# Reordering of the prompt-attention tiles, a new clock-driven schedule for the paged decode steps, and a split of the key transposes into two separately signalled halves

A Trainium2 kernel in raw Bass, reviewed for correctness before it was run.

## The reference

~~~python
import math, functools
import jax, jax.numpy as jnp
from jax import lax
import numpy as np
D_MODEL = 1024
BATCH = 1
SEQ = 1024
DEPTH = 1
DEC_BATCH = 8
DEC_SEQ = 4
PAST_LEN = 2048
PAGE_SIZE = 128
D_MIX = D_MODEL
D_A = D_MIX // 2
D_B = D_MIX - D_A
H_A = 4
DV_A = D_A // H_A
DK_A = DV_A // 2
H_B = 4
DH_B = D_B // H_B
CONV_W = 4
CHUNK = 64
Q_BLOCK = 128
PLE_DIM = 256
EPS = 1e-6
D_IN = 4 * D_A + 3 * D_B
SPLITS = [D_A, 2 * D_A, 3 * D_A, 4 * D_A, 4 * D_A + D_B, 4 * D_A + 2 * D_B]
kernel_name = "hymba_diffattn_mlstm_step"
def rmsnorm(x, g):
    xf = x.astype(jnp.float32)
    y = xf * lax.rsqrt(jnp.mean(xf * xf, axis=-1, keepdims=True) + EPS)
    return (y * g.astype(jnp.float32)).astype(x.dtype)
def headwise_rmsnorm(x, g):
    return rmsnorm(x, g.reshape(x.shape[-2:]))
def diff_attend(q, k, v, q_pos, k_pos, lam):
    s = jnp.einsum('bqhmd,bkhmd->bhmqk', q.astype(jnp.float32), k.astype(jnp.float32)) * (DK_A ** -0.5)
    mask = k_pos[None, :] <= q_pos[:, None]
    p = jax.nn.softmax(jnp.where(mask, s, -jnp.inf), axis=-1)
    w = p[:, :, 0] - lam * p[:, :, 1]
    return jnp.einsum('bhqk,bkhd->bqhd', w, v.astype(jnp.float32))
def attend_prompt(q, k, v, lam):
    B, S = q.shape[:2]
    nb = S // Q_BLOCK
    qb = q.reshape(B, nb, Q_BLOCK, H_A, 2, DK_A).swapaxes(0, 1)
    q_pos = jnp.arange(S).reshape(nb, Q_BLOCK)
    k_pos = jnp.arange(S)
    out = lax.map(lambda t: diff_attend(t[0], k, v, t[1], k_pos, lam), (qb, q_pos))
    return out.swapaxes(0, 1).reshape(B, S, H_A, DV_A)
def attend_paged(q, k, v, lam, cache_k, cache_v, page_table):
    DB, T = q.shape[:2]
    P = page_table.shape[1] * PAGE_SIZE
    pk = cache_k[page_table].reshape(DB, P, H_A, 2, DK_A)
    pv = cache_v[page_table].reshape(DB, P, H_A, DV_A)
    k_all = jnp.concatenate([pk, k.astype(pk.dtype)], axis=1)
    v_all = jnp.concatenate([pv, v.astype(pv.dtype)], axis=1)
    q_pos = P + jnp.arange(T)
    k_pos = jnp.arange(P + T)
    return diff_attend(q, k_all, v_all, q_pos, k_pos, lam)
def causal_conv(xb, buf, w, b):
    S = xb.shape[1]
    xpad = jnp.concatenate([buf.astype(xb.dtype), xb], axis=1)
    out = b + sum(xpad[:, j:j + S] * w[j] for j in range(CONV_W))
    return out, xpad[:, -(CONV_W - 1):]
def mlstm_scan(q, k, v, ig, lf, C0, n0, m0):
    B, S, H, DH = q.shape
    L = math.gcd(S, CHUNK)
    nc = S // L
    f32 = jnp.float32
    def chunks4(a):
        return a.astype(f32).reshape(B, nc, L, H, DH).transpose(1, 0, 3, 2, 4)
    def chunks3(a):
        return a.astype(f32).reshape(B, nc, L, H).transpose(1, 0, 3, 2)
    tril = jnp.tril(jnp.ones((L, L), dtype=bool))
    def step(carry, xs):
        C, n, m = carry
        qc, kc, vc, ic, fc = xs
        b = jnp.cumsum(fc, axis=-1)
        Dm = jnp.where(tril, b[..., :, None] - b[..., None, :] + ic[..., None, :], -jnp.inf)
        inter = b + m[..., None]
        m_t = jnp.maximum(inter, jnp.max(Dm, axis=-1))
        wD = jnp.exp(Dm - m_t[..., None])
        w_in = jnp.exp(inter - m_t)
        sqk = jnp.einsum('bhtd,bhsd->bhts', qc, kc) * wD
        num = w_in[..., None] * jnp.einsum('bhtd,bhde->bhte', qc, C) + jnp.einsum('bhts,bhse->bhte', sqk, vc)
        den = w_in * jnp.einsum('bhtd,bhd->bht', qc, n) + jnp.sum(sqk, axis=-1)
        h = num / jnp.maximum(jnp.abs(den), jnp.exp(-m_t))[..., None]
        bL = b[..., -1]
        g = bL[..., None] - b + ic
        m_new = jnp.maximum(bL + m, jnp.max(g, axis=-1))
        decay = jnp.exp(bL + m - m_new)
        wg = jnp.exp(g - m_new[..., None])
        C_new = decay[..., None, None] * C + jnp.einsum('bhs,bhsd,bhse->bhde', wg, kc, vc)
        n_new = decay[..., None] * n + jnp.einsum('bhs,bhsd->bhd', wg, kc)
        return (C_new, n_new, m_new), h
    carry0 = (C0.astype(f32), n0.astype(f32), m0.astype(f32))
    (C1, n1, m1), h = lax.scan(step, carry0, (chunks4(q), chunks4(k), chunks4(v), chunks3(ig), chunks3(lf)))
    h = h.transpose(1, 0, 3, 2, 4).reshape(B, S, H, DH)
    return h, C1, n1, m1
def hybrid_layer(x, p, attend, conv_buf, C0, n0, m0, lam_init, w):
    B, S, _ = x.shape
    h = rmsnorm(x, w['pre_g'])
    u = h @ w['w_in']
    qa, ka, va, za, xb, ob, zb = jnp.split(u, SPLITS, axis=-1)
    q = qa.reshape(B, S, H_A, 2, DK_A)
    k = ka.reshape(B, S, H_A, 2, DK_A)
    v = va.reshape(B, S, H_A, DV_A)
    f32 = jnp.float32
    lam = (jnp.exp(jnp.sum(w['lq1'].astype(f32) * w['lk1'].astype(f32)))
           - jnp.exp(jnp.sum(w['lq2'].astype(f32) * w['lk2'].astype(f32))) + lam_init)
    a = attend(q, k, v, lam)
    a = headwise_rmsnorm(a, w['attn_g']) * (1.0 - lam_init)
    a = a.reshape(B, S, D_A).astype(x.dtype) * jax.nn.silu(za)
    xc, new_buf = causal_conv(xb, conv_buf, w['conv_w'], w['conv_b'])
    xch = jax.nn.silu(xc).reshape(B, S, H_B, DH_B)
    qb = jnp.einsum('bshd,hde->bshe', xch, w['wq_b'])
    kb = jnp.einsum('bshd,hde->bshe', xch, w['wk_b']) * (DH_B ** -0.5)
    vb = jnp.einsum('bshd,hde->bshe', xb.reshape(B, S, H_B, DH_B), w['wv_b'])
    gates = jnp.concatenate([qb, kb, vb], axis=-1).reshape(B, S, 3 * D_B) @ w['w_if'] + w['b_if']
    ig = gates[..., :H_B].astype(f32)
    lf = jax.nn.log_sigmoid(gates[..., H_B:].astype(f32))
    hb, C1, n1, m1 = mlstm_scan(qb, kb, vb, ig, lf, C0, n0, m0)
    hb = hb * jax.nn.sigmoid(ob.reshape(B, S, H_B, DH_B).astype(f32))
    hb = headwise_rmsnorm(hb, w['mlstm_g']) + w['mlstm_skip'].reshape(H_B, DH_B) * xch
    bo = hb.reshape(B, S, D_B).astype(x.dtype) * jax.nn.silu(zb)
    y = jnp.concatenate([a, bo], axis=-1) @ w['w_out']
    x = x + rmsnorm(y, w['post_g'])
    gate = jax.nn.sigmoid(x @ w['ple_gate'])
    x = x + rmsnorm(gate * (p.astype(x.dtype) @ w['ple_w']), w['ple_g'])
    return x, (k.reshape(B, S, H_A, 2 * DK_A), v, new_buf, C1, n1, m1)
def setup_inputs(seed: int = 0) -> dict:
    key = jax.random.key(seed)
    ks = jax.random.split(key, 40)
    f32 = jnp.float32
    def nrm(k, shape, scale):
        return jax.random.normal(k, shape, f32) * scale
    n_pages = PAST_LEN // PAGE_SIZE
    n_used = DEC_BATCH * n_pages
    n_pool = n_used + n_used // 4
    page_table = jax.random.permutation(ks[0], n_pool)[:n_used].reshape(DEC_BATCH, n_pages).astype(jnp.int32)
    f_bias = jnp.broadcast_to(jnp.linspace(3.0, 6.0, H_B), (DEPTH, H_B)) + nrm(ks[1], (DEPTH, H_B), 0.1)
    i_bias = nrm(ks[2], (DEPTH, H_B), 0.1)
    return {
        'x_prompt': nrm(ks[3], (BATCH, SEQ, D_MODEL), 1.0),
        'x_sample': nrm(ks[4], (DEC_BATCH, DEC_SEQ, D_MODEL), 1.0),
        'cache_k': nrm(ks[5], (DEPTH, n_pool, PAGE_SIZE, H_A, 2 * DK_A), 1.0),
        'cache_v': nrm(ks[6], (DEPTH, n_pool, PAGE_SIZE, H_A, DV_A), 1.0),
        'state_conv': nrm(ks[7], (DEPTH, DEC_BATCH, CONV_W - 1, D_B), 1.0),
        'state_C': nrm(ks[8], (DEPTH, DEC_BATCH, H_B, DH_B, DH_B), DH_B ** -0.5),
        'state_n': nrm(ks[9], (DEPTH, DEC_BATCH, H_B, DH_B), 1.0),
        'state_m': nrm(ks[10], (DEPTH, DEC_BATCH, H_B), 1.0),
        'page_table': page_table,
        'p_prompt': nrm(ks[11], (DEPTH, BATCH, SEQ, PLE_DIM), 1.0),
        'p_sample': nrm(ks[12], (DEPTH, DEC_BATCH, DEC_SEQ, PLE_DIM), 1.0),
        'norm_pre_g': 1.0 + nrm(ks[13], (DEPTH, D_MODEL), 0.05),
        'norm_post_g': 1.0 + nrm(ks[14], (DEPTH, D_MODEL), 0.05),
        'w_in': nrm(ks[15], (DEPTH, D_MODEL, D_IN), D_MODEL ** -0.5),
        'lam_q1': nrm(ks[16], (DEPTH, DK_A), 0.1),
        'lam_k1': nrm(ks[17], (DEPTH, DK_A), 0.1),
        'lam_q2': nrm(ks[18], (DEPTH, DK_A), 0.1),
        'lam_k2': nrm(ks[19], (DEPTH, DK_A), 0.1),
        'attn_norm_g': 1.0 + nrm(ks[20], (DEPTH, D_A), 0.05),
        'conv_w': nrm(ks[21], (DEPTH, CONV_W, D_B), CONV_W ** -0.5),
        'conv_b': nrm(ks[22], (DEPTH, D_B), 0.02),
        'w_q_b': nrm(ks[23], (DEPTH, H_B, DH_B, DH_B), DH_B ** -0.5),
        'w_k_b': nrm(ks[24], (DEPTH, H_B, DH_B, DH_B), DH_B ** -0.5),
        'w_v_b': nrm(ks[25], (DEPTH, H_B, DH_B, DH_B), DH_B ** -0.5),
        'w_if': nrm(ks[26], (DEPTH, 3 * D_B, 2 * H_B), 0.3 * (3 * D_B) ** -0.5),
        'b_if': jnp.concatenate([i_bias, f_bias], axis=-1),
        'mlstm_norm_g': 1.0 + nrm(ks[27], (DEPTH, D_B), 0.05),
        'mlstm_skip': 1.0 + nrm(ks[28], (DEPTH, D_B), 0.05),
        'w_out': nrm(ks[29], (DEPTH, D_MIX, D_MODEL), D_MIX ** -0.5),
        'ple_w': nrm(ks[30], (DEPTH, PLE_DIM, D_MODEL), PLE_DIM ** -0.5),
        'ple_gate_w': nrm(ks[31], (DEPTH, D_MODEL, D_MODEL), D_MODEL ** -0.5),
        'ple_norm_g': 1.0 + nrm(ks[32], (DEPTH, D_MODEL), 0.05),
    }
def reference(x_prompt, x_sample, cache_k, cache_v, state_conv, state_C, state_n, state_m, page_table,
              p_prompt, p_sample, norm_pre_g, norm_post_g, w_in, lam_q1, lam_k1, lam_q2, lam_k2,
              attn_norm_g, conv_w, conv_b, w_q_b, w_k_b, w_v_b, w_if, b_if, mlstm_norm_g, mlstm_skip,
              w_out, ple_w, ple_gate_w, ple_norm_g):
    B = x_prompt.shape[0]
    xp, xs = x_prompt, x_sample
    outs_p, outs_s = [], []
    for l in range(DEPTH):
        w = {'pre_g': norm_pre_g[l], 'post_g': norm_post_g[l], 'w_in': w_in[l],
             'lq1': lam_q1[l], 'lk1': lam_k1[l], 'lq2': lam_q2[l], 'lk2': lam_k2[l],
             'attn_g': attn_norm_g[l], 'conv_w': conv_w[l], 'conv_b': conv_b[l],
             'wq_b': w_q_b[l], 'wk_b': w_k_b[l], 'wv_b': w_v_b[l], 'w_if': w_if[l], 'b_if': b_if[l],
             'mlstm_g': mlstm_norm_g[l], 'mlstm_skip': mlstm_skip[l], 'w_out': w_out[l],
             'ple_w': ple_w[l], 'ple_gate': ple_gate_w[l], 'ple_g': ple_norm_g[l]}
        lam_init = 0.8 - 0.6 * math.exp(-0.3 * l)
        conv0 = jnp.zeros((B, CONV_W - 1, D_B), xp.dtype)
        C0 = jnp.zeros((B, H_B, DH_B, DH_B), jnp.float32)
        n0 = jnp.zeros((B, H_B, DH_B), jnp.float32)
        m0 = jnp.zeros((B, H_B), jnp.float32)
        xp, st_p = hybrid_layer(xp, p_prompt[l], attend_prompt, conv0, C0, n0, m0, lam_init, w)
        attend_sample = functools.partial(attend_paged, cache_k=cache_k[l], cache_v=cache_v[l], page_table=page_table)
        xs, st_s = hybrid_layer(xs, p_sample[l], attend_sample, state_conv[l], state_C[l], state_n[l], state_m[l], lam_init, w)
        outs_p.append(st_p)
        outs_s.append(st_s)
    kp, vp, cp, Cp, np_, mp = [jnp.stack([o[i] for o in outs_p]) for i in range(6)]
    ks_, vs_, cs_, Cs_, ns_, ms_ = [jnp.stack([o[i] for o in outs_s]) for i in range(6)]
    return (xp, xs, kp, vp, cp, Cp, np_, mp, ks_, vs_, cs_, Cs_, ns_, ms_)
_drawn_inputs = setup_inputs
def setup_inputs(seed=0):
    import zlib
    import numpy as np
    out = dict(_drawn_inputs(seed))
    spreads = {}
    factors = {}
    for name, (base, spread) in spreads.items():
        noise = np.random.default_rng([zlib.crc32(name.encode()), seed]).standard_normal(out[name].shape)
        drawn = base * np.exp(spread * noise) if base else spread * noise
        out[name] = __import__('jax').numpy.asarray(drawn.astype(out[name].dtype))
    for name, factor in factors.items():
        out[name] = (out[name] * factor).astype(out[name].dtype)
    return out
~~~

## The kernel before

This version passed the check below.

Parts that the change does not touch are left out, as marked.

~~~python
import concourse.bass as bass
from concourse import mybir
from contextlib import ExitStack
F32 = mybir.dt.float32
F32R = mybir.dt.float32r
I32 = mybir.dt.int32
BF16 = mybir.dt.bfloat16
ALU = mybir.AluOpType
ACT = mybir.ActivationFunctionType
AX = mybir.AxisListType
P = 128
D = 1024
H = 4
DH = 128
SEQ = 1024
NSEQ, STEPS = 8, 4
SMP = NSEQ * STEPS
TOK = SEQ + SMP
KC = D // P
NT = 28
CH = SEQ // P
PAGE = 128
PAGES = 16
PAST = PAGE * PAGES
POOL = 160
GP = 2
GROUPS = PAGES // GP
PLE = 256
EPS = 1e-6
NEG = -1e30
LOWEST = -3.4e38
LAM_INIT = 0.8 - 0.6
KSCALE = DH ** -0.5
QSCALE = 64 ** -0.5
PARAMS = 11
QA, KA, VA, ZA, XB, OB, ZB = (4 * n for n in range(7))
HALF = SEQ // 2
FIRST = HALF + SMP
PIECE = FIRST // 2
ORDER = [first + n for first in (XB, OB, ZB, QA, KA, VA, ZA) for n in range(4)]
PIECES = 4 * NT
EVENTS = 3 * NT
WEIGHTS = 2 * NT
WEIGHTS_DONE = [2 * w + 2 if w < NT else NT + w + 1 for w in range(WEIGHTS)]
XT = [(t * P, P) for t in range(CH)] + [(SEQ, SMP)]
HEAD = [0, 1, 2, 3, 8, 4, 5, 6, 7]
def bc(ap, n):
    return ap.rearrange("p (h o) -> p h o", o=1).broadcast_to([ap.shape[0], ap.shape[1], n])
def lead(ap, n):
    return ap.rearrange("p (o t) -> p o t", o=1).broadcast_to([ap.shape[0], n, ap.shape[1]])
FILLS = [(1, 0, 2, 1, 1, 1, 1)] + 3 * [(1, 1, 2, 1, 1, 1, 1)] + [(1, 0, 3, 3, 2, 2, 2), (1, 1, 3, 1, 1, 1, 2),
                                                               (1, 1, 3, 1, 1, 1, 2), (1, 1, 3, 1, 1, 2, 2)]
CONV_SAMPLE = 4 * H
CONV_FIRST = CONV_SAMPLE + 4 * H
CONV_SECOND = CONV_FIRST + 4 * H + 3 * H
UNITS = CH * H
PART = 512
PARTS = [-(-(CH - u // H) * P // PART) for u in range(UNITS)]
PARTS_BEFORE = [sum(PARTS[:u]) for u in range(UNITS + 1)]
BATCHES, PACK = 2, 4
KEY_STEPS = NSEQ * GROUPS
IN_BATCH = PACK * GROUPS
EXP_STEP = (IN_BATCH + 1, KEY_STEPS + 1)
COEF_STEP = (IN_BATCH + 6, KEY_STEPS + 8)
VALUE_STEP = [(IN_BATCH + 5, KEY_STEPS + 7)[m // IN_BATCH] + m % IN_BATCH for m in range(KEY_STEPS)]
AO_STEP = tuple(VALUE_STEP[IN_BATCH * (b + 1) - 1] + 1 for b in range(BATCHES))
NEW = PAGES // 4
TURNS = [(0, NEW), (0, 0), (0, 1), (0, 2), (0, 3), (1, 0), (1, NEW), (1, 1), (1, 2), (1, 3)]
TURN_STEP = {(b, t): (IN_BATCH + 4, KEY_STEPS + 5)[b] + (8 * t if t < NEW else b) for b, t in TURNS}
MERGE_STEP = AO_STEP[1] + 1
STEPS_OF_DECODE = MERGE_STEP + 3
VALUES_AT = {n: m for m, n in enumerate(VALUE_STEP)}
TURNS_AT = {n: [bt for bt in TURNS if TURN_STEP[bt] == n] for n in range(STEPS_OF_DECODE)}
FIRST_VALUES = [20 + 3 * q for q in range(4)]
PHASES = 4
BUSY_UNITS = UNITS + 2
COST = [1.75 * (n < KEY_STEPS) + 0.65 * (n in VALUES_AT) + 0.45 * len(TURNS_AT[n]) for n in range(AO_STEP[1])]
SHARES = 2 * [0.0] + 6 * [2.5] + [4.4 / PHASES for _ in range(BUSY_UNITS * PHASES)] + 2 * PHASES * [0.0]
POSITIONS = len(SHARES)
DECODED = []
for pos in range(POSITIONS):
    reached = sum(SHARES[:pos + 1]) / sum(SHARES) * sum(COST) + 0.01
    DECODED.append(sum(sum(COST[:n + 1]) <= reached for n in range(len(COST)))
                   + min(4, max(0, (pos + 1 - CH - BUSY_UNITS * PHASES) // 2)))
def tile_of(u):
    return CH - 1 - u // H
def key_step(m):
    b, r = divmod(m, IN_BATCH)
    return b, r // PACK, r % PACK
def scored(m):
    return m + 1 + m // IN_BATCH
def stored(b, g):
    return (GROUPS + 1) * b + g + 1
def turned(b, t):
    return TURNS.index((b, t)) + 1
def program(nc, io):
    ctx = ExitStack()
    with ctx:
        def sb(name, shape, dt=F32):
            return ctx.enter_context(nc.sbuf_tensor(name, shape, dt))
        def sem(name):
            return ctx.enter_context(nc.semaphore(name))
        ps = ctx.enter_context(nc.psum_tensor("ps", [P, 8, 512], F32))
# ... lines 104 to 130 left out
        U1 = sb("U1", [P, NT, HALF])
        def tok(tile, t0, n, rows=slice(0, P)):
            if t0 >= SEQ:
                return U0[rows, tile, HALF + t0 - SEQ:HALF + t0 - SEQ + n]
# ... lines 135 to 149 left out
        GT = place("GT", [P, P])
# ... lines 151 to 216 left out
        S = [None, place("S1", [P, PAST + SMP])]
# ... lines 218 to 238 left out
        AO = place("AO", [P, BATCHES, DH])
# ... lines 240 to 255 left out
        def rtok(tile, t0, n):
            if t0 >= SEQ:
                return r0[:, tile, HALF + t0 - SEQ:HALF + t0 - SEQ + n]
            return r0[:, tile, t0:t0 + n] if t0 < HALF else r1[:, tile, t0 - HALF:t0 - HALF + n]
        rows = [place(f"rows{n}", [P, D], offset=u0_base + VA * FIRST * 4 + n * D * 4) for n in range(2)]
        rows.append(place("rows2", [P, D], offset=u1_base + VA * HALF * 4))
        gpost = place("gpost", [P, D], offset=u1_base + VA * HALF * 4 + D * 4)
        half_k = KC // 2
        wgate = [place("wgate0", [P, half_k, D], offset=u0_base + XB * FIRST * 4),
                 place("wgate1", [P, half_k, D], offset=u1_base + XB * HALF * 4)]
        wgate_lo = [place("wgate_lo0", [P, half_k, D], F32R, offset=u0_base + XB * FIRST * 4),
                    place("wgate_lo1", [P, half_k, D], F32R, offset=u1_base + XB * HALF * 4)]
        wout_lo = place("wout_lo", [P, KC, D], F32R, offset=weights_in)
        wout_k = [wout[:, k, :] for k in range(KC)]
        wout_lo_k = [wout_lo[:, k, :] for k in range(KC)]
        wgate_k = [wgate[k // half_k][:, k % half_k, :] for k in range(KC)]
        wgate_lo_k = [wgate_lo[k // half_k][:, k % half_k, :] for k in range(KC)]
        names = """masks_ready gpre_in sumsq_ready rstd_ready h_ready hT_ready hhi_ready hlo_ready whi_ready wlo_ready
            piece_done u_stored gated ag_ready iota_ready lam_sum wqkv_in ptab_in cs_in conv_step silu_ready
            zero_ready q8_ready s_gate_step s_gate_exp s_kwm s_cu s_C s_h_gated
            s_bo_t pT_ready pT_act proj_ready qk_stored v_stored k_used v_used kT_act kT_dve
            scores_ready s_stored negmax_ready p_ready coef_ready ao_ready ao_step
            gates_ready kvtok_ready sqk_ready gate_step gate_exp rows_exp GT_ready
            AB_ready gt_stored kw_ready arg_ready E_ready W_ready inter_ready intra_ready nd_scaled
            nd_ready cu_ready C_done obT_ready h_gated sq_ready hrs_ready hn_ready hTr_ready
            bo_t bo_done xsk_ready kt_ready vt_ready kt_stored vt_stored out_v_prompt score_pair
            row_min pexp w_done wT_ready wT_stored pv_ready psq prs on_ready onT_ready a_done wgate_in
            y_ready y_x prow_T prow_stored pw_ready x1T_ready gate_ready gate_sig t_done out_ready
            params_in out_sample out_state mean_ready w_step soft_step hist_in row_sq row_rs
            row_step plew_in gpost_in den_sq w_hi w_lo cat_hi cat_lo x1T_hi x1T_lo""".split()
        s = {n: sem(n) for n in names}
        once = {"pe": """vecT_ready hist_ready nT_ready weights_T folded s_q_proj s_k_proj s_v_proj s_gates s_kvtok s_sqk s_GT
            s_AB s_inter s_intra s_obT s_nrow s_hT state_ready krow_ready vrow_ready xbrow_ready last3_ready as_T_ready as_T2""",
                "act": """lam_exp vec_ready hist_stored n_stored qkT_stored wqk_stored s_q_stored s_k_stored s_vaug
            s_E s_nd_scaled s_sq s_nout state_stored krow_stored vrow_stored xbrow_stored last3_stored as_norm as_n2""",
                "dve": """lam_ready wvT_stored wg_stored xpad_new s_kw s_arg s_W s_nd s_hn s_bo as_done""",
                "pool": """ident_ready s_rs mask_w_zero mask_w_ready as_hrs"""}
        signal, done = {}, {}
        for engine, steps in once.items():
            steps_done = sem(f"{engine}_once")
            for n, name in enumerate(steps.split()):
                signal[name], done[name] = (steps_done, 1), (steps_done, n + 1)
        x_in = [sem("x_in0"), sem("x_in1")]
# ... lines 299 to 317 left out
        def _(sp):
# ... lines 319 to 389 left out
            def key_pages(n):
# ... lines 391 to 393 left out
                if n >= 4:
                    sp.wait_ge(s["k_used"], n - 3)
                for k in range(GP):
                    sp.dma_start(Kr[:, GP * (n % 4) + k, :],
# ... lines 398 to 402 left out
            for pos in range(POSITIONS):
# ... lines 404 to 411 left out
                if pos == CH - 1:
# ... lines 413 to 427 left out
                    put("gpost_in", gpost[:, :], io["norm_post_g"][0:1, :].broadcast_to([P, D]))
            sp.wait_ge(s["pT_ready"], turned(0, 3))
            sp.wait_ge(s["scores_ready"], scored(KEY_STEPS - 1) + 1)
            out_w = io["w_out"][0].rearrange("(k p) n -> p k n", p=P)
            for n in range(4):
# ... lines 433 to 458 left out
            for q in range(18):
# ... lines 460 to 466 left out
                if 3 <= q + 2 < 18:
                    load_rows(q + 2)
            sp.wait_ge(s["out_sample"], 16 * (NSEQ + 6))
            sp.wait_ge(s["out_state"], 48)
            for n in range(2):
# ... lines 472 to 476 left out
        def _(pool):
# ... lines 478 to 501 left out
            nc.gpsimd.iota(iot[:, 4:8], pattern=[[1, STEPS]], base=1, channel_multiplier=0).then_inc(s["iota_ready"], 1)
            nc.gpsimd.iota(iot[:, 8:12], pattern=[[8, PACK]], base=0, channel_multiplier=0).then_inc(s["iota_ready"], 1)
            pool.wait_ge(s["zero_ready"], 4 + 5)
            nc.gpsimd.affine_select(out=mask_t[:, :], in_=mask_t[:, :], compare_op=ALU.is_ge, fill=NEG, base=0,
# ... lines 506 to 579 left out
            def value_pages(q):
# ... lines 581 to 583 left out
                if q >= 4:
                    pool.wait_ge(s["v_used"], q - 3)
                for k in range(GP):
                    nc.gpsimd.dma_start(Vr[:, GP * (q % 4) + k, :],
# ... lines 588 to 614 left out
        def _(act):
# ... lines 616 to 636 left out
            def evict(e):
                act.wait_ge(s["piece_done"], e + 1)
                if e == 2 * NT - 8:
                    act.wait_ge(s["out_sample"], 16 * 3)
                    act.wait_ge(s["s_cu"], NSEQ)
                if e == 2 * NT:
# ... lines 643 to 654 left out
            def gate_tiles(tile, hf, fn):
                U = (U0, U1)[hf]
# ... lines 657 to 751 left out
            def chunk(i):
                hf = i // H
                before_turn, before_gates, before_rows, before_inter, before_intra, before_turn_ob, after = FILLS[i]
                qbT, gat, G, E, nd = (b[hf] for b in (qbT_, gat_, G_, E_, nd_))
                act.wait_ge(s["proj_ready"], 2 * i + 1)
                copy(qbT[:, :, :], ps[:, 5, :].rearrange("p (h t) -> p h t", h=H), "qk_stored")
                fill(before_turn)
# ... lines 759 to 806 left out
            act.wait_ge(*done["state_ready"])
            for b in range(2):
                last = nc.scalar.activation(Caug[:, 2 * b:2 * b + 2, :].rearrange("p h d -> p (h d)"), ps[:, 6 + b, 0:258], ACT.Copy,
                                            scale=KSCALE)
            last.then_inc(*signal["state_stored"])
            act.wait_ge(*done["krow_ready"])
            copy(kS[:, :], ps[0:SMP, 4, :], "krow_stored")
            act.wait_ge(*done["vrow_ready"])
            copy(vS[:, :], ps[0:SMP, 5, :], "vrow_stored")
            act.wait_ge(*done["xbrow_ready"])
            copy(xbS[:, :], ps[0:SMP, 6, :], "xbrow_stored")
            act.wait_ge(*done["last3_ready"])
            copy(xbP[:, :], ps[0:3, 7, :], "last3_stored")
            def turn_out(b, t):
                act.wait_ge(s["pT_ready"], turned(b, t))
                if b:
                    act.wait_ge(s["v_used"], 8 * t + 8 if t < NEW else 1)
                if t < NEW:
                    copy(pT[:, 4 * t:4 * t + 4, :], ps[:, 2, :].rearrange("p (k r) -> p k r", k=4), "pT_act")
                else:
                    copy(pT[0:SMP, PAGES, :], ps[0:SMP, 3, 0:P], "pT_act")
            def decode(n):
                if n < KEY_STEPS:
                    act.wait_ge(s["k_used"], n + 1)
                    if n >= 2:
                        act.wait_ge(s["scores_ready"], scored(n - 2))
                    copy(kTs[:, n % 2, 0:2, :], ps[:, 0, :].rearrange("p (h k) -> p h k", h=2), "kT_act")
                if n in EXP_STEP:
                    b = EXP_STEP.index(n)
                    act.wait_ge(s["negmax_ready"], b + 1)
                    nc.scalar.activation(S[b][:, :], S[b][:, :], ACT.Exp, bias=negmax_s, accum_out=den_s[:, b:b + 1]
                                         ).then_inc(s["p_ready"], 1)
                for b, t in TURNS_AT[n]:
                    turn_out(b, t)
                if n == MERGE_STEP:
                    act.wait_ge(*done["as_T_ready"])
                    nc.scalar.activation(S[1][:, 0:P], ps[:, 0, 0:P], ACT.Square, scale=DH ** -0.5, accum_out=ss4[:, 0:1]
                                         ).then_inc(*signal["as_norm"])
                if n == MERGE_STEP + 1:
                    act.wait_ge(*done["as_hrs"])
                    copy(S[1][:, P:2 * P], ps[:, 0, 0:P], "as_n2", scale=rs4[:, 0:1])
            def keys_out(t):
                act.wait_ge(s["kt_ready"], t + 1)
                copy(ktok[:, t, :], ps[:, 4 + t % 2, :], "kt_stored")
                if t == 2:
                    gate_tiles(ZA, 0, ACT.Silu)
                if t == 3:
                    gate_tiles(ZA, 1, ACT.Silu)
                    nc.scalar.preload_act_table_set("natural_log_exp_and_others")
            def head_exp(u):
# ... lines 857 to 871 left out
            def heads_square(i):
                act.wait_ge(s["pv_ready"], H * (i + 1))
                if i == 0:
                    act.wait_ge(s["out_sample"], 16 * (NSEQ + 6))
                if i >= 2:
                    act.wait_ge(s["onT_ready"], i - 1)
# ... lines 878 to 900 left out
            def cat_part(j):
                t0, n = XT[j]
                nc.scalar.activation(rtok(slice(0, H), t0, n), tok(slice(ZA, ZA + H), t0, n), ACT.Copy)
                nc.scalar.activation(rtok(slice(H, 2 * H), t0, n), tok(slice(ZB, ZB + H), t0, n), ACT.Copy).then_inc(s["cat_hi"], 1)
            def x1_part(j):
                t0, n = XT[j]
# ... lines 907 to 951 left out
        def _(dve):
# ... lines 953 to 1161 left out
            def divide(n, nd, step, first, nd_sem, nd_count, ob_sem, ob_count, bank):
                dve.wait_ge(nd_sem, nd_count)
                nc.vector.scalar_tensor_tensor(out=rd4[0:n, :], in0=nd[0:n, :, DH], scalar=-1.0, in1=GT[0:n, 96:100],
                                               op0=ALU.mult, op1=ALU.max).then_inc(step, 1)
                dve.wait_ge(step, first + 1)
                nc.vector.tensor_tensor(rd4[0:n, :], rd4[0:n, :], nd[0:n, :, DH], ALU.max).then_inc(step, 1)
                dve.wait_ge(step, first + 2)
                nc.vector.reciprocal(rd4[0:n, :], rd4[0:n, :]).then_inc(step, 1)
# ... lines 1170 to 1177 left out
            for h in range(H):
                nc.vector.tensor_scalar(xchS[:, h, :], xchS[:, h, :], skip[:, h:h + 1], None, ALU.mult
                                        ).then_inc(s["s_bo_t"], 1)
            conv_first(15, 16)
            fill()
# ... lines 1183 to 1186 left out
            dve.wait_ge(*done["s_hT"])
            dve.wait_ge(s["s_bo_t"], H)
            for h in range(H):
                nc.vector.scalar_tensor_tensor(out=boS[:, h * SMP:(h + 1) * SMP], in0=ps[:, 7, h * SMP:(h + 1) * SMP],
                                               scalar=mlstm_g[:, h:h + 1], in1=xchS[:, h, :],
                                               op0=ALU.mult, op1=ALU.add).then_inc(s["s_bo_t"], 1)
            fill()
            dve.wait_ge(s["s_bo_t"], 2 * H)
            dve.wait_ge(s["gated"], 2)
            z = tok(slice(ZB, ZB + H), SEQ, SMP)
# ... lines 1197 to 1213 left out
            def chunk(i):
# ... lines 1215 to 1217 left out
                def gstep(ins):
                    ins.then_inc(s["gate_step"], 1)
                dve.wait_ge(s["proj_ready"], 2 * i + 2)
                if i >= 1:
                    dve.wait_ge(s["cu_ready"], i)
                if i == H:
                    dve.wait_ge(s["zero_ready"], 18 + 3)
                nc.vector.tensor_copy(vaug[:, :, 0:DH], ps[:, 6, :].rearrange("p (h d) -> p h d", h=H)).then_inc(s["v_stored"], 1)
                fill(before_turn)
                if i % H:
# ... lines 1228 to 1314 left out
            dve.wait_ge(s["u_stored"], EVENTS)
            def scores_out(b, g):
                k = GP * PAGE
                dve.wait_ge(s["scores_ready"], scored(IN_BATCH * b + PACK * g + PACK - 1) + (g == GROUPS - 1))
                if b and g == 0:
                    dve.wait_ge(s["negmax_ready"], b)
                nc.vector.tensor_scalar(S[b][:, g * k:(g + 1) * k], ps[:, 2, 0:k], 1.0, LOWEST,
                                        ALU.mult, ALU.max, accum_out=gmax[:, g:g + 1]).then_inc(s["s_stored"], 1)
                if g == GROUPS - 1:
                    new = S[b][:, PAST:PAST + SMP]
                    nc.vector.tensor_tensor(new, ps[:, 2, 384:384 + SMP], mask_pack[:, 16 - 16 * b:48 - 16 * b], ALU.add
                                            ).then_inc(s["s_stored"], 1)
                    dve.wait_ge(s["s_stored"], stored(b, GROUPS))
                    nc.vector.tensor_reduce(gmax[:, GROUPS:GROUPS + 1], new, AX.X, ALU.max).then_inc(s["soft_step"], 1)
                    dve.wait_ge(s["soft_step"], 3 * b + 1)
                    if b:
                        dve.wait_ge(s["p_ready"], b)
                    nc.vector.tensor_reduce(negmax_s, gmax[:, :], AX.X, ALU.max, negate=True).then_inc(s["negmax_ready"], 1)
            def own_coefficients(b):
                den = coef_s[:, b:b + 1]
# ... lines 1335 to 1338 left out
                dve.wait_ge(s["soft_step"], 3 * b + 3)
                nc.vector.tensor_scalar(coef[:, PACK * b:PACK * b + PACK], rowmask, den, None, ALU.mult
                                        ).then_inc(s["coef_ready"], 1)
            def own_values(b):
                dve.wait_ge(s["v_used"], IN_BATCH * (b + 1))
                dve.wait_ge(s["coef_ready"], b + 1)
                for j in range(PACK):
                    out, own = ps[:, 3, j * DH:(j + 1) * DH], coef[:, PACK * b + j:PACK * b + j + 1]
                    if j == 0:
                        ins = nc.vector.tensor_scalar(AO[:, b, :], out, own, None, ALU.mult)
                    else:
                        dve.wait_ge(s["ao_step"], 3 * b + j)
                        ins = nc.vector.scalar_tensor_tensor(out=AO[:, b, :], in0=out, scalar=own, in1=AO[:, b, :],
                                                             op0=ALU.mult, op1=ALU.add)
                    ins.then_inc(s["ao_ready" if j == PACK - 1 else "ao_step"], 1)
            def decode(n):
                if 1 <= n <= KEY_STEPS and n % PACK == 0:
                    b, g, j = key_step(n - 1)
                    scores_out(b, g)
                if n < KEY_STEPS:
                    dve.wait_ge(s["k_used"], n + 1)
                    if n >= 2:
                        dve.wait_ge(s["scores_ready"], scored(n - 2))
                    nc.vector.tensor_copy(kTs[:, n % 2, 2:4, :], ps[:, 1, :].rearrange("p (h k) -> p h k", h=2)
                                          ).then_inc(s["kT_dve"], 1)
                if n in COEF_STEP:
                    own_coefficients(COEF_STEP.index(n))
                if n in AO_STEP:
                    own_values(AO_STEP.index(n))
                if n == STEPS_OF_DECODE - 1:
                    dve.wait_ge(*done["as_T2"])
                    z = tok(slice(ZA, ZA + H), SEQ, SMP)
                    dve.wait_ge(s["gated"], 5)
                    nc.vector.tensor_tensor(z, z, ps[:, 1, 0:P].rearrange("p (h t) -> p h t", h=H), ALU.mult
                                            ).then_inc(*signal["as_done"])
            def values_out(t):
                dve.wait_ge(s["vt_ready"], t + 1)
                nc.vector.tensor_copy(vtok[:, t, :], ps[:, 6 + t % 2, :]).then_inc(s["vt_stored"], 1)
            def head_rows(u, c):
                n, slot = (tile_of(u) + 1) * P, u % (2 * H)
                pair = PARTS_BEFORE[u] + c
                first, k = part_of(u, c)
# ... lines 1381 to 1385 left out
                for m in range(2):
                    last = c == PARTS[u] - 1
                    least = st[:, slot, m:m + 1] if last else st[:, slot, 6 + m:7 + m]
                    if c:
                        dve.wait_ge(s["row_min"], 2 * pair - 1 + m)
                    if not last:
                        nc.vector.tensor_scalar(pp[:, u % 2, m, first:first + k], score_part(m, k), -QSCALE, -LOWEST,
                                                ALU.mult, ALU.min, accum_out=least).then_inc(s["row_min"], 1)
                    else:
                        nc.vector.tensor_tensor_reduce(pp[:, u % 2, m, first:first + k], score_part(m, k),
                                                       mask_w[:, PART - k:PART], -QSCALE,
                                                       st[:, slot, 6 + m:7 + m] if c else -LOWEST, ALU.add, ALU.min, least
                                                       ).then_inc(s["row_min"], 1)
            def head_weights(u):
                n, slot = (tile_of(u) + 1) * P, u % (2 * H)
                ratio = st[:, slot, 4:5]
                dve.wait_ge(s["pexp"], 2 * u + 2)
                nc.vector.reciprocal(ratio, st[:, slot, 3:4]).then_inc(s["w_step"], 1)
                dve.wait_ge(s["w_step"], 2 * u + 1)
                nc.vector.tensor_scalar(ratio, st[:, slot, 2:3], ratio, neg_lam, ALU.mult, ALU.mult).then_inc(s["w_step"], 1)
                dve.wait_ge(s["w_step"], 2 * u + 2)
                nc.vector.scalar_tensor_tensor(out=pp[:, u % 2, 0, 0:n], in0=pp[:, u % 2, 1, 0:n], scalar=ratio,
                                               in1=pp[:, u % 2, 0, 0:n], op0=ALU.mult, op1=ALU.add).then_inc(s["w_done"], 1)
            def heads_scale(i):
                dve.wait_ge(s["prs"], i + 1)
                nc.vector.scalar_tensor_tensor(out=on[:, i % 2, :].rearrange("p (h d) -> p h d", h=H),
                                               in0=ps[:, 7, :].rearrange("p (h d) -> p h d", h=H),
                                               scalar=EPS ** -0.5, in1=bc(si[:, i % 2, 8:12], DH), op0=ALU.mult, op1=ALU.mult
                                               ).then_inc(s["on_ready"], 1)
            def heads_gate(i):
                dve.wait_ge(s["onT_ready"], i + 1)
                dve.wait_ge(s["gated"], 6)
                z = tok(slice(ZA, ZA + H), (CH - 1 - i) * P, P)
                nc.vector.tensor_tensor(z, z, ps[:, 6, :].rearrange("p (h t) -> p h t", h=H), ALU.mult
                                        ).then_inc(s["a_done"], 1)
            def attend(u, phase):
                if phase == 0 and u < UNITS:
                    head_rows(u, 0)
                if phase == 0 and u >= 6 and u % H == 2:
                    heads_scale(u // H - 1)
                if phase == 1 and u >= 7 and u % H == 3:
                    heads_gate(u // H - 1)
                if phase == 1 and 1 <= u <= UNITS:
                    head_weights(u - 1)
                if phase == 2 and two(u):
                    head_rows(u, 1)
            for pos in range(POSITIONS):
                if pos < CH:
                    values_out(pos)
                else:
                    if pos == CH:
                        dve.wait_ge(*done["mask_w_ready"])
                    attend(*divmod(pos - CH, PHASES))
                for n in range(DECODED[pos - 1] if pos else 0, DECODED[pos]):
                    decode(n)
            dve.wait_ge(s["gpost_in"], 16)
            def low(out, whole, high):
                return nc.vector.tensor_tensor(out, whole, high.bitcast(F32), ALU.subtract)
            def cat_rest(j):
                t0, n = XT[j]
# ... lines 1446 to 1501 left out
        def _(pe):
# ... lines 1503 to 1512 left out
            def mm(out, lhsT, rhs, start=True, stop=True, **more):
                return nc.tensor.matmul(out, lhsT, rhs, start=start, stop=stop, **more)
            def turn(out, in_, name=None):
                ins = nc.tensor.transpose(out, in_, ident[0:in_.shape[0], 0:in_.shape[0]])
                if name:
# ... lines 1518 to 1661 left out
            def finish(i):
# ... lines 1663 to 1666 left out
                else:
                    pe.wait_ge(s["v_stored"], i + 2)
                for h in range(H):
                    last = turn(ps[:, 6, h * P:(h + 1) * P], nd[:, h, 0:DH])
                last.then_inc(s["hTr_ready"], 1)
            def chunk(i):
# ... lines 1673 to 1684 left out
                for h in range(H):
                    last = mm(ps[:, 5, h * P:(h + 1) * P], wqk[:, h, :], x[h])
                last.then_inc(s["proj_ready"], 1)
                for h in range(H):
                    last = turn(ps[:, 4, h * P:(h + 1) * P], x[h])
# ... lines 1690 to 1696 left out
                for h in range(H):
                    last = mm(ps[:, 6, h * P:(h + 1) * P], tok(XB + h, i * P, P), wkv[:, 1, h, :])
                last.then_inc(s["proj_ready"], 1)
                if i == 0:
                    pe.wait_ge(*done["s_bo"])
# ... lines 1702 to 1708 left out
                fill(before_gates)
                pe.wait_ge(s["qk_stored"], i + 1)
                pe.wait_ge(s["v_stored"], i + 1)
                if i >= 1:
                    pe.wait_ge(s["bo_done"], i)
# ... lines 1714 to 1741 left out
                for h in range(H):
                    last = turn(ps[:, 6, h * P:(h + 1) * P], tok(OB + h, i * P, P))
                last.then_inc(s["obT_ready"], 1)
                fill(after)
# ... lines 1746 to 1753 left out
            pe.wait_ge(s["C_done"], CH)
            pe.wait_ge(s["bo_done"], CH)
            for h in range(H):
                last = mm(ps[:, 6 + h // 2, 129 * (h % 2):129 * (h % 2) + 129], wkv_[1][:, 0, h, :], Caug[:, h, :])
            last.then_inc(*signal["state_ready"])
            for bank, tile, t0, n, name in ((4, KA, SEQ, SMP, "krow_ready"), (5, VA, SEQ, SMP, "vrow_ready"),
                                            (6, XB, SEQ, SMP, "xbrow_ready"), (7, XB, SEQ - 3, 3, "last3_ready")):
                if bank == 6:
                    pe.wait_ge(*done["state_stored"])
                for h in range(H):
                    last = turn(ps[0:n, bank, h * P:(h + 1) * P], tok(tile + h, t0, n))
                last.then_inc(*signal[name])
            pe.wait_ge(s["u_stored"], EVENTS)
            def keys(n):
                pe.wait_ge(k_in[n % 4], 32 * (n // 4 + 1))
                if n >= 1:
                    pe.wait_ge(s["kT_act"], n)
                    pe.wait_ge(s["kT_dve"], n)
                for h in range(H):
                    for k in range(GP):
                        last = turn(ps[:, h // 2, ((h % 2) * GP + k) * P:((h % 2) * GP + k + 1) * P],
                                    Kr[:, GP * (n % 4) + k, h * P:(h + 1) * P])
                last.then_inc(s["k_used"], 1)
            def scores(m):
                b, g, j = key_step(m)
                pe.wait_ge(s["kT_act"], m + 1)
                pe.wait_ge(s["kT_dve"], m + 1)
                if m == 0:
                    pe.wait_ge(s["q8_ready"], NSEQ + 2 * PACK)
                elif j == 0:
                    pe.wait_ge(s["s_stored"], stored(b, g) - 1)
                    turns = [turned(*bt) for bt in TURNS if TURN_STEP[bt] <= m]
                    if turns:
                        pe.wait_ge(s["pT_act"], turns[-1])
                for h in range(H):
                    last = mm(ps[32 * h:32 * h + 32, 2, 0:GP * PAGE], q8[:, PACK * b + j, h, :], kTs[:, m % 2, h, :],
                              j == 0, j == PACK - 1)
                last.then_inc(s["scores_ready"], 1)
                if g == GROUPS - 1 and j == PACK - 1:
                    for jj in range(PACK):
                        for h in range(H):
                            last = mm(ps[32 * h:32 * h + 32, 2, 384:384 + SMP], q8[:, PACK * b + jj, h, :],
                                      tok(KA + h, SEQ, SMP), jj == 0, jj == PACK - 1)
                    last.then_inc(s["scores_ready"], 1)
            def turn_weights(b, t):
# ... lines 1799 to 1806 left out
                else:
                    pe.wait_ge(s["s_stored"], stored(1, GROUPS))
                    if t:
                        pe.wait_ge(s["pT_act"], turned(b, t) - 1)
                for k in range(4):
                    last = turn(ps[:, 2, k * P:(k + 1) * P], S[b][:, (4 * t + k) * P:(4 * t + k + 1) * P])
                last.then_inc(s["pT_ready"], 1)
            def values(m):
                b, v, j = key_step(m)
                pe.wait_ge(v_in[m % 4], 32 * (m // 4 + 1))
                if m % IN_BATCH == 0:
                    pe.wait_ge(s["pT_act"], turned(b, NEW))
                    pe.wait_ge(*done["vrow_stored"])
                    for h in range(H):
                        mm(ps[32 * h:32 * h + 32, 3, :].rearrange("p (j d) -> p j d", j=PACK),
                           pT[0:SMP, PAGES, 32 * h:32 * h + 32], lead(vS[:, h * DH:(h + 1) * DH], PACK))
                if j == 0:
                    pe.wait_ge(s["pT_act"], turned(b, v // 2))
                for n in range(GP):
                    for h in range(H):
                        last = mm(ps[32 * h:32 * h + 32, 3, j * DH:(j + 1) * DH], pT[:, GP * v + n, 32 * h:32 * h + 32],
                                  Vr[:, GP * (m % 4) + n, h * DH:(h + 1) * DH], False, v == GROUPS - 1 and n == GP - 1,
                                  skip_group_check=True)
                last.then_inc(s["v_used"], 1)
            def decode(n):
                if 1 <= n <= KEY_STEPS:
                    scores(n - 1)
                if n < KEY_STEPS:
                    keys(n)
                for b, t in TURNS_AT[n]:
                    turn_weights(b, t)
                if n in VALUES_AT:
                    values(VALUES_AT[n])
                if n == MERGE_STEP:
                    pe.wait_ge(s["ao_ready"], BATCHES)
                    for b in range(BATCHES):
                        last = mm(ps[:, 0, 0:P], place_pack[:, b, :], AO[:, b, :], b == 0, b == BATCHES - 1)
                    last.then_inc(*signal["as_T_ready"])
                if n == MERGE_STEP + 1:
                    pe.wait_ge(*done["as_n2"])
                    turn(ps[:, 1, 0:P], S[1][:, P:2 * P], "as_T2")
            def prompt_keys_and_values(t):
                if t < 2:
                    pe.wait_ge(*done[("krow_stored", "vrow_stored")[t]])
                    pe.wait_ge(*done[("xbrow_stored", "last3_stored")[t]])
                else:
                    pe.wait_ge(s["kt_stored"], t - 1)
                    pe.wait_ge(s["vt_stored"], t - 1)
                for h in range(H):
                    last = turn(ps[:, 4 + t % 2, h * P:(h + 1) * P], tok(KA + h, t * P, P))
                last.then_inc(s["kt_ready"], 1)
                for h in range(H):
                    last = turn(ps[:, 6 + t % 2, h * P:(h + 1) * P], tok(VA + h, t * P, P))
                last.then_inc(s["vt_ready"], 1)
            def head_scores(u, c):
                i, h = tile_of(u), u % H
                pair = PARTS_BEFORE[u] + c
                first, k = part_of(u, c)
# ... lines 1865 to 1891 left out
            def heads_back(i):
                pe.wait_ge(s["on_ready"], i + 1)
                pe.wait_ge(s["wT_stored"], PARTS_BEFORE[min(H * i + 6, UNITS)])
                for h in range(H):
                    last = turn(ps[:, 6, h * P:(h + 1) * P], on[:, i % 2, h * P:(h + 1) * P])
# ... lines 1897 to 1990 left out
OUTS = [("y_prompt", (1, SEQ, D)), ("y_sample", (NSEQ, STEPS, D)), ("k_prompt", (1, 1, SEQ, H, DH)),
# ... lines 1992 to 1995 left out
def kernel(**inputs):
# ... lines 1997 to 2001 left out
    for name, a in inputs.items():
        a = np.ascontiguousarray(a)
        arrays[f"in_{name}"] = a
        io[name] = nc.dram_tensor(f"in_{name}", a.shape, mybir.dt.from_np(a.dtype), kind="ExternalInput").ap()
    for name, shape in OUTS:
        io[name] = nc.dram_tensor(f"out_{name}", shape, F32, kind="ExternalOutput").ap()
# ... lines 2008 to 2011 left out
~~~

## The change

The change interleaves the paged sample attention with the prompt attention more evenly. Prompt tiles run in the order of `TILES`, small ones first, and `DECODED` comes from a running clock that weighs attention work, decode cost and the pace of page loads. Key transposes are signalled per PSUM bank (`k_turned`, `k_used`), so ScalarE can copy bank 0 while TensorE fills bank 1. Inside a decode step TensorE issues the next keys before the previous scores, and VectorE copies keys before it evacuates scores.

~~~diff
--- before.py
+++ after.py
@@ -54,10 +54,13 @@
 CONV_FIRST = CONV_SAMPLE + 4 * H
 CONV_SECOND = CONV_FIRST + 4 * H + 3 * H
 UNITS = CH * H
 PART = 512
-PARTS = [-(-(CH - u // H) * P // PART) for u in range(UNITS)]
+TILES = [0, 1, 2, 3, 7, 6, 5, 4]
+PARTS = [-(-(TILES[u // H] + 1) * P // PART) for u in range(UNITS)]
 PARTS_BEFORE = [sum(PARTS[:u]) for u in range(UNITS + 1)]
+def tile_of(u):
+    return TILES[u // H]
 BATCHES, PACK = 2, 4
 KEY_STEPS = NSEQ * GROUPS
 IN_BATCH = PACK * GROUPS
 EXP_STEP = (IN_BATCH + 1, KEY_STEPS + 1)
@@ -72,19 +75,24 @@
 VALUES_AT = {n: m for m, n in enumerate(VALUE_STEP)}
 TURNS_AT = {n: [bt for bt in TURNS if TURN_STEP[bt] == n] for n in range(STEPS_OF_DECODE)}
 FIRST_VALUES = [20 + 3 * q for q in range(4)]
 PHASES = 4
-BUSY_UNITS = UNITS + 2
-COST = [1.75 * (n < KEY_STEPS) + 0.65 * (n in VALUES_AT) + 0.45 * len(TURNS_AT[n]) for n in range(AO_STEP[1])]
-SHARES = 2 * [0.0] + 6 * [2.5] + [4.4 / PHASES for _ in range(BUSY_UNITS * PHASES)] + 2 * PHASES * [0.0]
-POSITIONS = len(SHARES)
-DECODED = []
+COST = [1.55 * (n < KEY_STEPS) + 0.65 * (n in VALUES_AT) + 0.45 * len(TURNS_AT[n]) for n in range(AO_STEP[1])]
+PAGES_AT = [(n < KEY_STEPS) + (n in VALUES_AT) for n in range(AO_STEP[1])]
+ATTEND = CH * [0.95] + [(0.2 + 0.72 * (tile_of(u) + 1)) / PHASES if u < UNITS else 0.3
+                        for u in range(UNITS + 4) for _ in range(PHASES)]
+POSITIONS = len(ATTEND)
+DECODED, clock = [], 0.0
 for pos in range(POSITIONS):
-    reached = sum(SHARES[:pos + 1]) / sum(SHARES) * sum(COST) + 0.01
-    DECODED.append(sum(sum(COST[:n + 1]) <= reached for n in range(len(COST)))
-                   + min(4, max(0, (pos + 1 - CH - BUSY_UNITS * PHASES) // 2)))
-def tile_of(u):
-    return CH - 1 - u // H
+    clock += ATTEND[pos]
+    n = DECODED[-1] if pos else 0
+    most = (1 if n < KEY_STEPS else 3) + n
+    while n < min(len(COST), most) and clock >= 2.5 + 1.95 * sum(PAGES_AT[:n + 1]):
+        clock += COST[n]
+        n += 1
+    if n == len(COST) and pos >= POSITIONS - 2 * PHASES:
+        n += (pos - (POSITIONS - 2 * PHASES)) // 2 + 1
+    DECODED.append(max(n, DECODED[-1] if pos else 0))
 def key_step(m):
     b, r = divmod(m, IN_BATCH)
     return b, r // PACK, r % PACK
 def scored(m):
@@ -272,9 +280,9 @@
         wgate_lo_k = [wgate_lo[k // half_k][:, k % half_k, :] for k in range(KC)]
         names = """masks_ready gpre_in sumsq_ready rstd_ready h_ready hT_ready hhi_ready hlo_ready whi_ready wlo_ready
             piece_done u_stored gated ag_ready iota_ready lam_sum wqkv_in ptab_in cs_in conv_step silu_ready
             zero_ready q8_ready s_gate_step s_gate_exp s_kwm s_cu s_C s_h_gated
-            s_bo_t pT_ready pT_act proj_ready qk_stored v_stored k_used v_used kT_act kT_dve
+            s_bo_t pT_ready pT_act proj_ready qk_stored v_stored k_turned k_used v_used kT_act kT_dve
             scores_ready s_stored negmax_ready p_ready coef_ready ao_ready ao_step
             gates_ready kvtok_ready sqk_ready gate_step gate_exp rows_exp GT_ready
             AB_ready gt_stored kw_ready arg_ready E_ready W_ready inter_ready intra_ready nd_scaled
             nd_ready cu_ready C_done obT_ready h_gated sq_ready hrs_ready hn_ready hTr_ready
@@ -818,17 +826,19 @@
             act.wait_ge(*done["last3_ready"])
             copy(xbP[:, :], ps[0:3, 7, :], "last3_stored")
             def turn_out(b, t):
                 act.wait_ge(s["pT_ready"], turned(b, t))
+                if turned(b, t) == 1:
+                    act.wait_ge(s["out_sample"], 16 * (NSEQ + 6))
                 if b:
                     act.wait_ge(s["v_used"], 8 * t + 8 if t < NEW else 1)
                 if t < NEW:
                     copy(pT[:, 4 * t:4 * t + 4, :], ps[:, 2, :].rearrange("p (k r) -> p k r", k=4), "pT_act")
                 else:
                     copy(pT[0:SMP, PAGES, :], ps[0:SMP, 3, 0:P], "pT_act")
             def decode(n):
                 if n < KEY_STEPS:
-                    act.wait_ge(s["k_used"], n + 1)
+                    act.wait_ge(s["k_turned"], n + 1)
                     if n >= 2:
                         act.wait_ge(s["scores_ready"], scored(n - 2))
                     copy(kTs[:, n % 2, 0:2, :], ps[:, 0, :].rearrange("p (h k) -> p h k", h=2), "kT_act")
                 if n in EXP_STEP:
@@ -1351,17 +1361,17 @@
                         ins = nc.vector.scalar_tensor_tensor(out=AO[:, b, :], in0=out, scalar=own, in1=AO[:, b, :],
                                                              op0=ALU.mult, op1=ALU.add)
                     ins.then_inc(s["ao_ready" if j == PACK - 1 else "ao_step"], 1)
             def decode(n):
-                if 1 <= n <= KEY_STEPS and n % PACK == 0:
-                    b, g, j = key_step(n - 1)
-                    scores_out(b, g)
                 if n < KEY_STEPS:
                     dve.wait_ge(s["k_used"], n + 1)
                     if n >= 2:
                         dve.wait_ge(s["scores_ready"], scored(n - 2))
                     nc.vector.tensor_copy(kTs[:, n % 2, 2:4, :], ps[:, 1, :].rearrange("p (h k) -> p h k", h=2)
                                           ).then_inc(s["kT_dve"], 1)
+                if 1 <= n <= KEY_STEPS and n % PACK == 0:
+                    b, g, j = key_step(n - 1)
+                    scores_out(b, g)
                 if n in COEF_STEP:
                     own_coefficients(COEF_STEP.index(n))
                 if n in AO_STEP:
                     own_values(AO_STEP.index(n))
@@ -1414,9 +1424,9 @@
                                                ).then_inc(s["on_ready"], 1)
             def heads_gate(i):
                 dve.wait_ge(s["onT_ready"], i + 1)
                 dve.wait_ge(s["gated"], 6)
-                z = tok(slice(ZA, ZA + H), (CH - 1 - i) * P, P)
+                z = tok(slice(ZA, ZA + H), TILES[i] * P, P)
                 nc.vector.tensor_tensor(z, z, ps[:, 6, :].rearrange("p (h t) -> p h t", h=H), ALU.mult
                                         ).then_inc(s["a_done"], 1)
             def attend(u, phase):
                 if phase == 0 and u < UNITS:
@@ -1765,16 +1775,16 @@
                 last.then_inc(*signal[name])
             pe.wait_ge(s["u_stored"], EVENTS)
             def keys(n):
                 pe.wait_ge(k_in[n % 4], 32 * (n // 4 + 1))
-                if n >= 1:
-                    pe.wait_ge(s["kT_act"], n)
-                    pe.wait_ge(s["kT_dve"], n)
-                for h in range(H):
-                    for k in range(GP):
-                        last = turn(ps[:, h // 2, ((h % 2) * GP + k) * P:((h % 2) * GP + k + 1) * P],
-                                    Kr[:, GP * (n % 4) + k, h * P:(h + 1) * P])
-                last.then_inc(s["k_used"], 1)
+                for half, (stored_half, turned_half) in enumerate((("kT_act", "k_turned"), ("kT_dve", "k_used"))):
+                    if n >= 1:
+                        pe.wait_ge(s[stored_half], n)
+                    for h in range(2):
+                        for k in range(GP):
+                            last = turn(ps[:, half, (h * GP + k) * P:(h * GP + k + 1) * P],
+                                        Kr[:, GP * (n % 4) + k, (2 * half + h) * P:(2 * half + h + 1) * P])
+                    last.then_inc(s[turned_half], 1)
             def scores(m):
                 b, g, j = key_step(m)
                 pe.wait_ge(s["kT_act"], m + 1)
                 pe.wait_ge(s["kT_dve"], m + 1)
@@ -1828,16 +1838,16 @@
                                   Vr[:, GP * (m % 4) + n, h * DH:(h + 1) * DH], False, v == GROUPS - 1 and n == GP - 1,
                                   skip_group_check=True)
                 last.then_inc(s["v_used"], 1)
             def decode(n):
+                if n < KEY_STEPS:
+                    keys(n)
                 if 1 <= n <= KEY_STEPS:
                     scores(n - 1)
-                if n < KEY_STEPS:
-                    keys(n)
+                if n in VALUES_AT:
+                    values(VALUES_AT[n])
                 for b, t in TURNS_AT[n]:
                     turn_weights(b, t)
-                if n in VALUES_AT:
-                    values(VALUES_AT[n])
                 if n == MERGE_STEP:
                     pe.wait_ge(s["ao_ready"], BATCHES)
                     for b in range(BATCHES):
                         last = mm(ps[:, 0, 0:P], place_pack[:, b, :], AO[:, b, :], b == 0, b == BATCHES - 1)
~~~

## The check

The check is the build for the chip, then a run in the instruction-level simulator with its race detector on. The run must end, and the outputs must be finite and agree with the reference within bounds. The ways it can end:

A. it passes
B. a data race: two accesses to the same memory (SBUF, PSUM or DRAM) that nothing orders, a PSUM bank conflict among them
C. a semaphore race: a wait that different increments can meet, or an increment or clear that is not ordered with a wait and can change what the wait sees
D. deadlock or hang: instructions wait on each other for ever, whether the build finds the cycle, the simulator stops, or the run times out
E. NaN or inf turns up in an output or on the way
F. wrong values: finite, but they differ from the reference by more than the check allows
G. a read of memory that was never written or still holds another tile's data, or an access out of bounds
H. the build refuses the kernel: no space, an operand or instruction that the hardware rules do not allow, or a check of the builder such as low-precision accumulation
I. the chip stops the program with an error

## The review, before the run

**Key halves, banks 0 and 1.** TensorE writes bank 0 after `kT_act >= n` and bank 1 after `kT_dve >= n`. ScalarE reads only bank 0 after `k_turned >= n+1`, and VectorE reads only bank 1 after `k_used >= n+1`. No two engines meet in a bank. `k_used` still follows all eight transposes, so the reload of `Kr` on SP stays safe.

**`kTs`, two slots.** Slot n%2 is rewritten only after `scores_ready >= scored(n - 2)`. TensorE issues scores(n-2) in step n-1, ahead of this wait. Safe.

**Score bank 2.** scores(4q) runs in step 4q+1 and needs `s_stored` from `scores_out` in VectorE step 4q. That evacuation needs scores(4q-1), issued in TensorE step 4q after keys(4q). keys(4q) needs its page loads and the copies of step 4q-1. There is no cycle.

**Values before turns.** Turns sit at steps 36, 36, 44, 52, 60, 69, 70, 77, 85 and 93. Values start at 37 and 71. Each page group's first value step is 37+8t or 71+8t, after its turn at 36+8t or 69+8t. No value step needs a turn of the same step.

**`turn_out` wait on `out_sample`.** `heads_square(0)` already waits for the same count. Step 36 falls at position 42, inside unit 8. The wait adds no visible cycle.

**Tile order.** `PARTS`, `PARTS_BEFORE`, `tile_of` and `heads_gate` all use `TILES`. `row_min` counts go by pair, so they are independent of order. The step from one-part to two-part units at u = 16 is new, and parts of that code are not shown. It carries a little risk.

**The schedule table, least trusted.** `AO_STEP[1]` is 103, so `len(COST)` is 103, `MERGE_STEP` is 104 and `STEPS_OF_DECODE` is 107. Every engine must therefore run steps 0 to 106. `POSITIONS` is 8 + 36·4 = 152.

For the last costed step, 102, the threshold is 2.5 + 1.95·128 = 252.1. Earlier costs add 145.3 − 0.65 = 144.65, so attention time must reach 107.45. Attention time is 102.48 after position 119 and grows by 0.95 per position, which puts step 102 at position 125. The cap of one step per position for key steps does not delay this, because step 63 lands at position 87. So n is 103 from position 125 on.

The tail is `if n == len(COST) and pos >= POSITIONS - 2 * PHASES`. At position 144, n is 103 and gains 0//2 + 1, so `DECODED` becomes 104. At position 145, `n = DECODED[-1]` is 104. The `while` cannot run, since `min(len(COST), most)` is 103. The equality test is now false, so 104 is appended again.

The same happens through position 151. The increment formula assumes n restarts from 103 each time, but it does not. The earlier formula added 1 to 4 to a freshly computed count and ended at 107.

Steps 104, 105 and 106 are therefore never emitted. VectorE's loop is `range(DECODED[pos - 1] if pos else 0, DECODED[pos])`, and `dve.wait_ge(s["gpost_in"], 16)` follows it with nothing to catch the remainder.

Step 103 (`own_values(1)`) runs. The merge matmul (`as_T_ready`), the square and scale (`as_norm`, `as_n2`), the transpose (`as_T2`) and VectorE's `as_done` do not. Each engine's once-semaphore stops short of these last counts; `dve_once` never reaches the value in `done["as_done"]`.

The output stage reads the sample columns of ZA on other engines (`cat_part` with j = 8) and must wait on `as_done`. That consumer is in omitted lines, but the signal likely serves it. Pool's `as_hrs` would also wait for ever if it is emitted outside the loop. If no wait existed, the sample columns of ZA, never multiplied by the attention, would give wrong values.

**Numerics.** Operand types and formulas are unchanged. One extra semaphore is unlikely to exceed the limit.

Chances: A 4%, B 4%, C 1%, D 86%, E 0.5%, F 2.5%, G 1%, H 0.5%, I 0.5%.

Forecast: D.

## The result

The version deadlocked.

~~~text
DeadlockException: Deadlock detected!
simulate(): machine quiescent with 42 timeline(s) still parked — deadlock:
  core 0 I-13352: parked on SemWait { wait: SyncWait { sync_type: semaphore, id: 219, ant_name: Some("cat_lo"), wait_mode: sem_ge_imm, wait_value: Some(1), wait_reg: None }, receive_overhead_ns: 12 }
  core 0 I-2245: parked on SemWait { wait: SyncWait { sync_type: semaphore, id: 224, ant_name: Some("dve_once"), wait_mode: sem_ge_imm, wait_value: Some(11), wait_reg: None }, receive_overhead_ns: 0 }
  core 0 I-4443: parked on SemWait { wait: SyncWait { sync_type: semaphore, id: 210, ant_name: Some("row_sq"), wait_mode: sem_ge_imm, wait_value: Some(1), wait_reg: None }, receive_overhead_ns: 35 }
  core 0 I-4445: parked on DeviceAcquire { device: Engine { engine: Pool, component: WAIT_STAGE }, role: OTHER, parts: DeviceParts { mask: 65535, mode: 0 } }
  core 0 I-4447: parked on DeviceAcquire { device: Engine { engine: Pool, component: WAIT_STAGE }, role: OTHER, parts: DeviceParts { mask: 65535, mode: 0 } }
  core 0 I-4449: parked on DeviceAcquire { device: Engine { engine: Pool, component: WAIT_STAGE }, role: OTHER, parts: DeviceParts { mask: 65535, mode: 0 } }
  core 0 I-4451: parked on DeviceAcquire { device: Engine { engine: Pool, component: WAIT_STAGE }, role: OTHER, parts: DeviceParts { mask: 65535, mode: 0 } }
  core 0 I-4453: parked on DeviceAcquire { device: Engine { engine: Pool, component: WAIT_STAGE }, role: OTHER, parts: DeviceParts { mask: 65535, mode: 0 } }
  core 0 I-4455: parked on DeviceAcquire { device: Engine { engine: Pool, component: WAIT_STAGE }, role: OTHER, parts: DeviceParts { mask: 65535, mode: 0 } }
  core 0 I-4457: parked on DeviceAcquire { device: Engine { engine: Pool, component: WAIT_STAGE }, role: OTHER, parts: DeviceParts { mask: 65535, mode: 0 } }
  core 0 I-4459: parked on DeviceAcquire { device: Engine { engine: Pool, component: WAIT_STAGE }, role: OTHER, parts: DeviceParts { mask: 65535, mode: 0 } }
  core 0 I-4467: parked on DeviceAcquire { device: Engine { engine: Pool, component: ISSUE_QUEUE }, role: OTHER, parts: DeviceParts { mask: 65535, mode: 0 } }
  core 0 I-5764: parked on SemWait { wait: SyncWait { sync_type: semaphore, id: 224, ant_name: Some("dve_once"), wait_mode: sem_ge_imm, wait_value: Some(11), wait_reg: None }, receive_overhead_ns: 8 }
  core 0 I-5765: parked on DeviceAcquire { device: Engine { engine: Activation, component: WAIT_STAGE }, role: OTHER, parts: DeviceParts { mask: 65535, mode: 0 } }
  core 0 I-5767: parked o
~~~

## The repair

A later version passed the same check. Against the failing version:

~~~diff
--- before.py
+++ after.py
@@ -80,24 +80,24 @@
 PAGES_AT = [(n < KEY_STEPS) + (n in VALUES_AT) for n in range(AO_STEP[1])]
 ATTEND = CH * [0.95] + [(0.2 + 0.72 * (tile_of(u) + 1)) / PHASES if u < UNITS else 0.3
                         for u in range(UNITS + 4) for _ in range(PHASES)]
 POSITIONS = len(ATTEND)
 DECODED, clock = [], 0.0
 for pos in range(POSITIONS):
     clock += ATTEND[pos]
     n = DECODED[-1] if pos else 0
     most = (1 if n < KEY_STEPS else 3) + n
-    while n < min(len(COST), most) and clock >= 2.5 + 1.95 * sum(PAGES_AT[:n + 1]):
+    while n < min(len(COST), most) and clock >= 2.5 + 2.02 * sum(PAGES_AT[:n + 1]):
         clock += COST[n]
         n += 1
-    if n == len(COST) and pos >= POSITIONS - 2 * PHASES:
-        n += (pos - (POSITIONS - 2 * PHASES)) // 2 + 1
-    DECODED.append(max(n, DECODED[-1] if pos else 0))
+    if len(COST) <= n < STEPS_OF_DECODE and pos % 2:
+        n += 1
+    DECODED.append(n)
 def key_step(m):
     b, r = divmod(m, IN_BATCH)
     return b, r // PACK, r % PACK
 def scored(m):
     return m + 1 + m // IN_BATCH
 def stored(b, g):
     return (GROUPS + 1) * b + g + 1
 def turned(b, t):
     return TURNS.index((b, t)) + 1
~~~

## Why

**The fault.** The new table stops short of the last three decode steps, so VectorE's `as_done` increment is never built.

`AO_STEP[1]` is 103, so `COST` has 103 entries. `MERGE_STEP` is 104 and `STEPS_OF_DECODE` is 107, so `DECODED` must end at 107. The tail was meant to supply the last four:

`if n == len(COST) and pos >= POSITIONS - 2 * PHASES:`
`n += (pos - (POSITIONS - 2 * PHASES)) // 2 + 1`

This increment fits a count taken afresh from 103 at every position, as the old formula took it. Here each position starts from `n = DECODED[-1] if pos else 0`.

`POSITIONS` is 152, so the tail opens at position 144. The last costed step needs clock 252.1. Costs before it give 144.65, so attention must reach 107.45, which happens at position 125.

At position 144, n is 103 and gains 0//2 + 1, giving 104. At position 145, n starts at 104. The `while` is bounded by `len(COST)` and the equality is false, so 104 is appended through position 151. Only a first arrival at 103 at position 150 or 151 would have given 107.

**From table to message.** In `decode`, step 104 holds the merge matmul (`as_T_ready`) and ScalarE's `as_norm`. Step 105 holds `as_n2` and `as_T2`, and step 106 holds `as_done`. VectorE's loop over `range(DECODED[pos - 1] if pos else 0, DECODED[pos])` ends after step 103 and goes on to `dve.wait_ge(s["gpost_in"], 16)`.

In the `once` table `as_done` is the eleventh VectorE name, so its wait is `dve_once` >= 11. The tool shows I-2245 and I-5764 parked on exactly that value.

There is no cycle. The instruction that should make the eleventh increment stands nowhere in VectorE's stream, so no order of execution could release the waiters.

I-5765 is parked at the Activation wait stage, which suggests that I-5764 is ScalarE's and blocks it. The parks on `cat_lo` and `row_sq` fit stages downstream of that, but the producing lines are not printed.

**The repair.** What removes the fault is `if len(COST) <= n < STEPS_OF_DECODE and pos % 2:` with `n += 1`. It accepts a carried count above 103 and adds one per odd position up to 107.

With the repaired factor the last costed step needs attention 116.41, reached at position 134. The count is then 104, 105, 106 and 107 at positions 135, 137, 139 and 141, ten before the end. The steps now exist on every engine that reads the table, so this is a cure.

Dropping `max(...)` changes nothing, because n starts from the previous entry and never falls.

The change from 1.95 to 2.02 is not needed for the count. With 1.95 and the new tail, the additions would fall at positions 125, 127, 129 and 131. That combination was not run, so whether it passes is not settled.

The repair leaves the rest of the change alone: the split of `keys`, the reorder in `decode`, `TILES` and the new `out_sample` wait. The repaired version passed, so none of these hangs under the repaired table.

**Not settled.** The printed list breaks off before all 42 parked timelines. The engine of I-2245 and the exact source lines of both `dve_once` waits are not shown.

## On a chip

A chip would hang too, because the program holds waits for `dve_once` >= 11 and no instruction that makes the eleventh increment. The code and the tool message show this, and "Debugging Trainium Hangs" in the Trainium skill lists unsatisfiable semaphore waits as a cause of kernel hangs; no chip run is shown.

## The review in hindsight

The review named the cause and chose the right letter. The deciding step was to run the table past its first tail position: "At position 145, `n = DECODED[-1]` is 104", followed by "The equality test is now false, so 104 is appended again." It then compared the final 104 with `STEPS_OF_DECODE` = 107 and named the instructions that would be missing.

It also carried the shortfall to a semaphore: "`dve_once` never reaches the value in `done["as_done"]`". The tool's wait value of 11 is that number, counted from the `once` table.

Its remark on Pool's `as_hrs` was conditional. The printed parks show no wait on `act_once`; the Pool entries stand beside a wait on `row_sq`.

The points it closed as safe (the key halves, the `kTs` slots, the score bank, the order of turns and values) and the tile order, to which it gave a little risk, are in the version that later passed.

## What to carry to other kernels

When a schedule table changes from a count recomputed at each position to one carried over, reread every tail rule: an equality test can hold at every position on a fresh value, but on a carried one it fails as soon as the tail itself has moved the count past the tested value. Compute the table's last entry and compare it with the total number of steps that the engines must run. A step that is never emitted removes its semaphore increments, and a wait outside the loop that no other increment can meet then parks for ever without a cycle.
